# A change to a kernel

A Trainium2 kernel in raw Bass. Each change is traced through the code before it is run; then its result is given, and at the end why.

## The inputs

From the reference program:

~~~python
D_MODEL = 2048
BATCH = 1
SEQ = 256
DEPTH = 1
DEC_BATCH = 8
DEC_SEQ = 1
PAST_LEN = 2048
PAGE_SIZE = 128
D_MIX = D_MODEL
D_HGRN = D_MIX // 2
HGRN_DK = 128
HGRN_DV = 128
HGRN_HEADS = D_HGRN // HGRN_DV
D_FORGET = HGRN_HEADS * HGRN_DK
D_POOL = D_MIX - D_HGRN
POOL_WINDOWS = (2, 4, 8, 16)
N_POOL = len(POOL_WINDOWS)
D_PG = D_POOL // N_POOL
POOL_BUF = max(POOL_WINDOWS) - 1
D_IN = 2 * D_FORGET + 2 * D_HGRN + D_POOL
D_FF = -(-(8 * D_MODEL) // (3 * 256)) * 256
PLE_DIM = 256
CHUNK = 16
EPS = 1e-6
kernel_name = "hymba_hgrn2_multiscale_pool_decoder"
_drawn_inputs = setup_inputs
def setup_inputs(seed: int = 0) -> dict:
    key = jax.random.key(seed)
    ks = jax.random.split(key, 20)
    f32 = jnp.float32
    def nrm(k, shape, scale):
        return jax.random.normal(k, shape, f32) * scale
    def gain(k, shape):
        return 1.0 + 0.02 * jax.random.normal(k, shape, f32)
    return {
        'x_prompt': nrm(ks[0], (BATCH, SEQ, D_MODEL), 1.0),
        'x_sample': nrm(ks[1], (DEC_BATCH, DEC_SEQ, D_MODEL), 1.0),
        'state_hgrn': nrm(ks[2], (DEPTH, DEC_BATCH, HGRN_HEADS, HGRN_DK, HGRN_DV), 0.5),
        'state_pool': nrm(ks[3], (DEPTH, DEC_BATCH, POOL_BUF, D_POOL), 1.0),
        'p_prompt': nrm(ks[4], (DEPTH, BATCH, SEQ, PLE_DIM), 1.0),
        'p_sample': nrm(ks[5], (DEPTH, DEC_BATCH, DEC_SEQ, PLE_DIM), 1.0),
        'g_mix': gain(ks[6], (DEPTH, D_MODEL)),
        'w_in': nrm(ks[7], (DEPTH, D_MODEL, D_IN), D_MODEL ** -0.5),
        'lb_logits': nrm(ks[8], (DEPTH, D_FORGET), 0.5),
        'g_head': gain(ks[9], (DEPTH, HGRN_DV)),
        'w_pool': nrm(ks[10], (DEPTH, N_POOL, D_PG, D_PG), D_PG ** -0.5),
        'pool_scale': gain(ks[11], (DEPTH, D_POOL)),
        'w_out': nrm(ks[12], (DEPTH, D_MIX, D_MODEL), D_MIX ** -0.5),
        'g_ffn': gain(ks[13], (DEPTH, D_MODEL)),
        'w_gate_up': nrm(ks[14], (DEPTH, D_MODEL, 2 * D_FF), D_MODEL ** -0.5),
        'w_down': nrm(ks[15], (DEPTH, D_FF, D_MODEL), D_FF ** -0.5),
        'w_ple': nrm(ks[16], (DEPTH, PLE_DIM, D_MODEL), PLE_DIM ** -0.5),
        'g_ple': gain(ks[17], (DEPTH, D_MODEL)),
        'w_ple_gate': nrm(ks[18], (DEPTH, D_MODEL, D_MODEL), D_MODEL ** -0.5),
        'g_final': gain(ks[19], (D_MODEL,)),
    }
def setup_inputs(seed=0):
    import zlib
    import numpy as np
    out = dict(_drawn_inputs(seed))
    spreads = {}
    factors = {'g_head': 7.106, 'pool_scale': 5.444, 'g_ffn': 4.746, 'g_ple': 7.438, 'g_final': 2.91}
    for name, (base, spread) in spreads.items():
        noise = np.random.default_rng([zlib.crc32(name.encode()), seed]).standard_normal(out[name].shape)
        drawn = base * np.exp(spread * noise) if base else spread * noise
        out[name] = __import__('jax').numpy.asarray(drawn.astype(out[name].dtype))
    for name, factor in factors.items():
        out[name] = (out[name] * factor).astype(out[name].dtype)
    return out
~~~

## The kernel

This version passes the check below. Parts that the changes do not touch are left out, as marked.

~~~python
from contextlib import ExitStack
import numpy as np
import concourse.bass as bass
from concourse import mybir
ALU = mybir.AluOpType
ACT = mybir.ActivationFunctionType
F32 = mybir.dt.float32
F16 = mybir.dt.float16
U8 = mybir.dt.uint8
P = 128
D = 2048
KT = D // P
SEQ = 256
NSAMP = 8
TOK = SEQ + NSAMP
# ... lines 16 to 28 left out
TPG = COLS // P
RAW_SLOTS = 4
HL_SLOTS = 8
# ... lines 32 to 49 left out
                 narrow=False, by_block=False, tpg=TPG):
        self.dmas, self.narrow = dmas, narrow
        self.groups, self.bpg, self.closed, self.after_pad = groups, bpg, closed, after_pad
        self.vstep = vstep or bpg
        self.tpg = tpg
        self.b0 = prev.b_end if prev else 0
        self.v0 = prev.v_end if prev else 0
        self.t0 = prev.t_end if prev else 0
        self.a0 = prev.a_end if prev else 0
        self.l0 = list(prev.l_end) if prev else [0] * RAW_SLOTS
        self.b_end = self.b0 + groups * bpg
        self.v_end = self.v0 + groups * self.vstep
        closings = groups * (bpg if closed else 1)
        self.t_end = self.t0 + tpg * closings
        self.a_end = self.a0 + (0 if by_block else (TPG - 1) * (closings - narrow))
        self.per = [sum((self.v0 + j) % RAW_SLOTS == s for j in range(bpg)) for s in range(RAW_SLOTS)]
        self.l_end = [self.l0[s] + groups * self.per[s] * dmas for s in range(RAW_SLOTS)]
    def block(self, i, j):
        return i * self.bpg + (self.b0 + j)
    def raw_slot(self, j):
        return (self.v0 + j) % RAW_SLOTS
    def hl_slot(self, j, half=0):
        return (self.v0 + half * self.vstep + j) % HL_SLOTS
    def landed(self, i, j):
        s = self.raw_slot(j)
        own = sum(self.raw_slot(k) == s for k in range(j + 1))
        return i * (self.per[s] * self.dmas) + (self.l0[s] + own * self.dmas)
    def pad(self, i):
        return self.after_pad if isinstance(i, int) and i == 0 else self.vstep - self.bpg
    def raw_before(self, i, j):
        return RAW_SLOTS - (self.pad(i) if j < RAW_SLOTS - self.pad(i) else 0)
    def hl_before(self, i, j):
        return HL_SLOTS - (self.pad(i) if j < HL_SLOTS - self.pad(i) else 0)
    def tile(self, i, n, j=0):
        return (j * self.tpg if self.closed else i * self.tpg) + (self.t0 + n)
    def one_tile(self, i):
        return self.narrow and isinstance(i, int) and i == self.groups - 1
    def tile_done(self, i, n, j=0):
        if self.one_tile(i):
            return "used", self.block(i, 2 * n + 1) + 1
        if n == TPG - 1:
            return "used", self.block(i, j if self.closed else self.bpg - 1) + 1
        return "acc_done", (j if self.closed else i) * (TPG - 1) + (self.a0 + n + 1)
S_IN = Stage(None, 10, 8)
OUT_GROUPS = D // COLS
S_OUT_O, S_OUT_P = [], []
for _ in range(OUT_GROUPS - 1):
    S_OUT_O.append(Stage(S_OUT_O[-1] if S_OUT_O else S_IN, 1, 4))
S_POOL = Stage(S_OUT_O[-1], 1, 2, closed=True)
S_OUT_O.append(Stage(S_POOL, 1, 4))
for _ in range(OUT_GROUPS):
    S_OUT_P.append(Stage(S_OUT_P[-1] if S_OUT_P else S_OUT_O[-1], 1, 4))
S_PLE = Stage(S_OUT_P[-1], 1, 4, closed=True)
S_FFN0 = Stage(S_PLE, 1, 8, dmas=2)
S_FFN = Stage(S_FFN0, DFF // 256 - 1, 8, by_block=True)
S_DOWN = Stage(S_FFN, D // 256, FT // 4, vstep=FT // 4 + 1, by_block=True, tpg=2)
S_GATE = Stage(S_DOWN, 4, 8, after_pad=1, narrow=True)
NBLOCKS = S_GATE.b_end
SIG_FFN = 6 * TPG
SIG_GATE = SIG_FFN + 2 * (DFF // 256)
IN_COLS = (0, 2, 4, 1, 3, 5, 6, 7, 8, 9)
IN_KIND = ("q", "f", "v", "q", "f", "v", "g", "g", "u", "u")
IN_HALF = (0, 0, 0, 1, 1, 1, 0, 1, 0, 1)
IN_GATED = (0, 1, 3, 4, 6, 7)
IN_BLOCKS = S_IN.b_end
QUAD_AT = (17, 41)
SAMPLE_AT = (26, 38, 50, 58)
BUF_AT, U_LAST_AT, OSS_AT = 44, (73, 81), 71
RMS_AT, ROOT_AT, SAMPLE_ROOT_AT = 64, 65, 72
O_NORM_AT, O_MIX_AT, SAMPLE_MIX_AT = (66, 67, 69, 71), (68, 70, 72, 74), 75
WINDOW_AT = (75, 77, 82, 84)
PD_HI_AT, PD_LO_AT = 86, 88
X_TURN_AT, X_LOAD_AT, PT_AT, CONST_AT = 42, 16, 16, 8
X_FIRST = 27
VEC_K, EXP_K = 8, 10
FFN_SPLITS = (6, 9, 12)
HALF_T = TOK // 2
FAST_PAIRS = (0, 1)
NPAIRS = len(FAST_PAIRS)
DOWN_PAIRS = (2, 4, 6, 8)
# ... lines 130 to 136 stand in the diff
MIX_BLOCKS = [(S_IN, b // 8, b % 8) for b in range(IN_BLOCKS)]
MIX_BLOCKS += [(st, 0, j) for st in S_OUT_O[:-1] for j in range(4)]
POOL_AT = len(MIX_BLOCKS)
MIX_BLOCKS += [(S_POOL, 0, j) for j in range(2)]
MIX_BLOCKS += [(st, 0, j) for st in S_OUT_O[-1:] + S_OUT_P for j in range(4)]
MIX_END = len(MIX_BLOCKS)
MIX_BLOCKS += [(S_PLE, 0, j) for j in range(4)]
JOBS = [("xs", "dve"), ("xq", "dve"), ("vec", "dve")]
JOBS += [(f"n1_{k}", "dve") for k in range(KT)]
for _b in range(MIX_END):
    if _b == PT_AT:
        JOBS += [(f"pt_{k}", "dve") for k in range(2)]
    for _c in range(QUADS):
        _r = _b - QUAD_AT[_c]
        if _r == 0:
            JOBS += [(f"dg_{_c}_{a}", "dve") for a in range(2)]
        elif _r in range(2, 16, 2):
            JOBS += [(f"lv_{_c}_{_r // 2 - 1}", "dve")]
        elif _r in (9, 11):
            JOBS += [(f"vt_{2 * _c + (_r - 9) // 2}", "act")]
        elif _r == 16:
            JOBS += [(f"cr_{_c}", "act")]
        elif _r in (18, 19):
            JOBS += [(f"ks_{2 * _c + _r - 18}", "act")]
        elif _r in (20, 21):
            JOBS += [(f"o_{2 * _c + _r - 20}", "act")]
        elif _r == 22:
            JOBS += [(f"sf_{_c}", "act")]
    for _p in range(PAIRS):
        _r = _b - SAMPLE_AT[_p]
        if _r == 0:
            JOBS += [(f"kv_{_p}", "act")]
        elif _r in (2, 4):
            JOBS += [(f"ou_{_p}_{_r - 2 + j}", "dve") for j in range(2)]
        elif _r == 10:
            JOBS += [(f"os_{_p}", "dve")]
    if _b == BUF_AT:
        JOBS += [("sb", "dve")]
    if _b in U_LAST_AT:
        JOBS += [(f"ut_{U_LAST_AT.index(_b)}", "act")]
    if _b == OSS_AT:
        JOBS += [("oss", "dve")]
    if _b in O_MIX_AT:
        JOBS += [(f"ot_{O_MIX_AT.index(_b)}", "dve")]
JOBS += [("hs", "dve"), ("hb", "dve"), ("es", "dve")]
Y_GROUPS = (range(0, 4), range(4, 8), range(8, 12))
Y_AT = (1, 3, 5)
for _c in range(3):
    JOBS += [(f"yp_{_c}_0", "dve"), (f"yp_{_c}_1", "act")]
JOBS += [("ya", "dve"), ("yp_3_1", "act"), ("yq", "act"), ("yb", "dve"), ("yp_3_0", "act")]
Y_LATE, Y_CUT, Y_EARLY = 12 * P, 6 * P, 8 * P
LATE_TILES = (2, 3)
LATE_COLS, LAST_COLS = slice(P, TOK), slice(0, P)
SUMS_BEHIND, LAST_TURNS_BEHIND = 30, 8
JOB = {name: n for n, (name, _) in enumerate(JOBS)}
JOB_BANKS = 4
MASKS = P + 2 * (P - 2)
def job_value(name):
    return JOB[name] + 1
def drained_value(n):
    return sum(e == JOBS[n][1] for _, e in JOBS[:n + 1])
def drain_of(name):
    return JOBS[JOB[name]][1], drained_value(JOB[name])
def build(nc, io):
    with ExitStack() as ctx:
        def sb(name, shape, dt=F32):
            return ctx.enter_context(nc.sbuf_tensor(name, shape, dt))
        def sem(name):
            return ctx.enter_context(nc.semaphore(name))
        raw = sb("raw", [P, RAW_SLOTS, BLOCK_KT * COLS])
        hl = sb("hl", [P, 2, HL_SLOTS * BLOCK_KT * COLS], F16)
        hi, lo = (hl[:, n, :].rearrange("p (s c) -> p s c", s=HL_SLOTS) for n in range(2))
        nrm = sb("nrm", [P, KT * TOK])
        mix = sb("mix", [P, KT * TOK])
        xe = sb("xe", [P, 3 * D])
        big = sb("big", [P, 6 * HEADS * TOK])
        hid = sb("hid", [P, KT * TOK])
        n_hi = nrm[:, 0:KT * TOK // 2].bitcast(F16).rearrange("p (k t) -> p k t", t=TOK)
        n_lo = nrm[:, KT * TOK // 2:].bitcast(F16).rearrange("p (k t) -> p k t", t=TOK)
        m_hi = mix[:, 0:KT * TOK // 2].bitcast(F16).rearrange("p (k t) -> p k t", t=TOK)
# ... lines 217 to 308 left out
        idle16 = hi[:, HL_SLOTS - 1, 0:TOK]
        acc = ctx.enter_context(nc.psum_tensor("acc", [P, TPG, 512], F32))
        wrk = ctx.enter_context(nc.psum_tensor("wrk", [P, JOB_BANKS, 512], F32))
        es_bank = JOB["es"] % JOB_BANKS
        third = [wrk[:, (es_bank + n) % JOB_BANKS, :] for n in (1, 2)]
        class Sums:
            def __init__(self, half, last=False):
                self.pair = acc[:, 2 * half:2 * half + 2, 0:TOK]
                self.a, self.b, self.c = acc[:, 2 * half, :], acc[:, 2 * half + 1, :], third[half]
# ... lines 318 to 328 left out
        job_done = sem("job_done")
# ... lines 330 to 339 left out
        n_hi_ready, n_ready, n_odd = sem("n_hi_ready"), sem("n_ready"), sem("n_odd")
# ... lines 341 to 360 left out
        def y_bank(eng, name):
            eng.wait_ge(job_done, job_value(name))
            return wrk[:, JOB[name] % JOB_BANKS, :]
# ... lines 364 to 503 left out
        def _(act):
# ... lines 505 to 511 left out
            def gates(st, i, ns, c, j=0, reuse=False):
                for n in ns:
# ... lines 514 to 516 left out
                    if st is S_IN and IN_KIND[i] == "f":
                        head, tail, smp = pieces(gate_t[:, n, :])
                        nc.scalar.activation(head, acc[:, n, 0:P], ACT.Sigmoid, scale=c)
                        nc.scalar.activation(backwards(tail), acc[:, n, P:SEQ], ACT.Sigmoid, scale=c)
                        nc.scalar.activation(smp, acc[:, n, SEQ:TOK], ACT.Sigmoid, scale=c).then_inc(gate_ready, 1)
                        continue
                    nc.scalar.activation(gate_t[:, n, :], acc[:, n, 0:TOK], ACT.Sigmoid, scale=c).then_inc(gate_ready, 1)
# ... lines 524 to 561 left out
            for k in range(KT):
# ... lines 563 to 571 left out
                nc.scalar.activation(n_hi[:, k, 0:SEQ], wrk[:, JOB[f"n1_{k}"] % JOB_BANKS, 0:SEQ], ACT.Copy,
                                     scale=gm8[:, k:k + 1]).then_inc(n_hi_ready, 1)
            def evict_in(i):
# ... lines 575 to 580 left out
                for n in range(TPG):
                    wait_tile(act, S_IN, i, n)
                    if IN_KIND[i] == "v":
                        head, tail, smp = pieces(v_all[:, TPG * IN_HALF[i] + n, :])
                        nc.scalar.activation(head, acc[:, n, 0:P], ACT.Copy, scale=C_N)
                        nc.scalar.activation(backwards(tail), acc[:, n, P:SEQ], ACT.Copy, scale=C_N)
                        nc.scalar.activation(smp, acc[:, n, SEQ:TOK], ACT.Copy, scale=C_N).then_inc(acc_free, 1)
                        continue
                    nc.scalar.activation(dst[:, TPG * IN_HALF[i] + n, :], acc[:, n, 0:TOK], ACT.Copy, scale=C_N)\
# ... lines 590 to 604 left out
            def quad_part(c, r):
                if r in range(0, 14, 2):
                    pack_keys(c, r // 2)
                if r in (9, 11):
                    name = f"vt_{2 * c + (r - 9) // 2}"
                    wait_job(name)
                    nc.scalar.activation(v_tok[:, r - 9:r - 7], wrk[:, JOB[name] % JOB_BANKS, :]
                                         .rearrange("p (h a v) -> p h a v", h=2, a=2), ACT.Copy).then_inc(drained["act"], 1)
                elif r == 16:
                    wait_job(f"cr_{c}")
                    nc.scalar.activation(scores[:, 2], wrk[:, JOB[f"cr_{c}"] % JOB_BANKS, :]
                                         .rearrange("p (h t) -> p h t", h=4), ACT.Copy).then_inc(drained["act"], 1)
                elif r in (18, 19):
                    name = f"ks_{2 * c + r - 18}"
                    wait_job(name)
                    nc.scalar.activation(k_end_tok[:, 2 * r - 36:2 * r - 34], wrk[:, JOB[name] % JOB_BANKS, :]
                                         .rearrange("p (h a v) -> p h a v", h=2, a=2), ACT.Copy).then_inc(drained["act"], 1)
                elif r in (20, 21):
# ... lines 623 to 626 left out
                    o_ps = wrk[:, JOB[f"o_{p}"] % JOB_BANKS, :].rearrange("p (h a v) -> p h a v", h=2, a=2)
# ... lines 628 to 632 left out
                elif r == 22:
# ... lines 634 to 636 left out
                    nc.scalar.activation(s_final[:], wrk[:, JOB[f"sf_{c}"] % JOB_BANKS, :]
# ... lines 638 to 641 left out
            def sample_part(p, r):
                if r == 0:
# ... lines 644 to 646 left out
                    nc.scalar.activation(kv_smp, wrk[:, JOB[f"kv_{p}"] % JOB_BANKS, :].bitcast(F16)
# ... lines 648 to 659 left out
            def pooled(j):
                for n in range(TPG):
                    wait_tile(act, S_POOL, 0, n, j)
                    k = TPG * j + n
                    nc.scalar.activation(m_hi[:, 8 + k, :], acc[:, n, 0:TOK], ACT.Copy, scale=ps8[:, k:k + 1])\
# ... lines 665 to 670 left out
            for b in range(MIX_END):
# ... lines 672 to 684 left out
                if b in U_LAST_AT:
                    n = U_LAST_AT.index(b)
                    wait_job(f"ut_{n}")
                    nc.scalar.activation(u_last[:, n * 512:(n + 1) * 512],
                                         wrk[0:POOL_BUF + NSAMP, JOB[f"ut_{n}"] % JOB_BANKS, :], ACT.Copy)\
# ... lines 690 to 705 left out
            for j in range(4):
                if j < 3:
                    split(S_FFN0, 0, j)
                for n in range(TPG):
                    wait_tile(act, S_PLE, 0, n, j)
                    nc.scalar.activation(e_all[:, TPG * j + n, :], acc[:, n, 0:TOK], ACT.Copy, scale=C_N)\
# ... lines 712 to 729 left out
            def ffn_group(i, nxt, i_nxt):
# ... lines 731 to 735 left out
                for n in range(2):
                    nc.scalar.activation(gate_t[:, n, :], acc[:, n, 0:TOK], ACT.Sigmoid, scale=C_FFN).then_inc(gate_ready, 1)
# ... lines 738 to 781 left out
            def late_sigmoid(n, cols, value):
                act.wait_ge(tail_acc, value)
                src = acc[:, late_bank(n, cols), cols]
# ... lines 785 to 812 left out
        def _(dve):
# ... lines 814 to 857 left out
            def bank(name):
                return wrk[:, JOB[name] % JOB_BANKS, :]
            nc.vector.memset(idle16, 0.0).then_inc(idle_ready, 1)
# ... lines 861 to 945 left out
            def evict_in(i):
# ... lines 947 to 949 left out
                for n in range(TPG):
# ... lines 951 to 956 left out
                    elif IN_KIND[i] == "q":
                        head, tail, smp = pieces(q_all[:, k, :])
                        for dst, src, gate in zip((head, backwards(tail), smp), pieces(acc[:, n, :]), pieces(gate_t[:, n, :])):
                            last = stt(dst, src, C_N * QSCALE, gate, ALU.mult, ALU.mult)
                        last.then_inc(acc_free, 1)
                    else:
                        stt(sg_all[:, k, :], acc[:, n, 0:TOK], C_N, gate_t[:, n, :], ALU.mult, ALU.mult).then_inc(acc_free, 1)
# ... lines 964 to 1108 left out
            def pooled(j):
                for n in range(TPG):
                    k = TPG * j + n
                    dve.wait_ge(mix_hi, PAIRS + k + 1)
                    stt(m_lo[:, 8 + k, :], acc[:, n, 0:TOK], ps8[:, k:k + 1], m_hi[:, 8 + k, :],
                        ALU.mult, ALU.subtract).then_inc(acc_free, 1)
            def out_tiles(st, i):
                for n in range(TPG):
                    wait_tile(dve, st, 0, n)
                    h = h_all[:, i * TPG + n, :]
                    stt(h, acc[:, n, 0:TOK], C_N, h, ALU.mult, ALU.add).then_inc(acc_free, 1)
# ... lines 1120 to 1228 left out
            def gate_ffn(g):
                dve.wait_ge(gate_ready, g * 2 + (SIG_FFN + 2))
                stt(tg32[:], acc[:, 0:2, 0:TOK], C_FFN, gate_t[:, 0:2, :], ALU.mult, ALU.mult).then_inc(acc_free, 2)
            def evac_ffn0():
                gate_ffn(0)
                dve.wait_ge(acc_free, S_FFN0.tile(0, 2))
                for n in range(2):
                    wait_tile(dve, S_FFN0, 0, 2 + n)
                    last = stt(a32[:, n, :], acc[:, 2 + n, 0:TOK], C_FFN, tg32[:, n, :], ALU.mult, ALU.mult)
# ... lines 1238 to 1536 left out
            dve.wait_ge(tail_chain, 6)
            late_gain(3, slice(P, SEQ))
            tt(h_smp.rearrange("p (b k) -> p b k", k=KT), h_all[:, :, SEQ:TOK].rearrange("p k b -> p b k"),
               g_fin.unsqueeze(1).to_broadcast([P, NSAMP, KT]), ALU.mult).then_inc(hg_part, 1)
            late_rstd("ya", 7, 2, slice(1, 3), 1)
            dve.wait_ge(drained["act"], drain_of("yp_2_1")[1])
            scaled(1, slice(0, Y_EARLY))
            scaled(1, slice(Y_EARLY, Y_LATE))
            late_tile(2, LAST_COLS, 3, 8, True)
            late_gain(2, LAST_COLS)
            late_tile(3, LAST_COLS, 4, 12, False)
            late_gain(3, LAST_COLS)
            late_rstd("yb", 8, 1, slice(0, 1), 2)
            dve.wait_ge(drained["dve"], drain_of("yp_2_0")[1])
            scaled(0, slice(0, Y_CUT))
            scaled(0, slice(Y_CUT, Y_LATE))
        @block.tensor
        def _(pe):
            mm = nc.tensor.matmul
            def first_block(small):
                for kk in range(BLOCK_KT):
                    pe.wait_ge(drained["dve"], drain_of(f"n1_{kk}")[1])
                    for n in range(TPG):
                        out, cols = acc[:, n, 0:TOK], slice(kk * COLS + n * P, kk * COLS + (n + 1) * P)
                        mm(out, hi[:, 0, cols], n_hi[:, kk, :], start=kk == 0, stop=False)
                        mm(out, hi[:, 0, cols], n_lo[:, kk, :], start=False, stop=False)
                        last = mm(out, lo[:, 0, cols], n_hi[:, kk, :], start=False, stop=False)
                        if kk:
                            next(small, None)
                last.then_inc(used, 1)
                for _ in small:
                    pass
            def stream(st, i, x_hi, x_lo, ready=None, layout=None, sigmoid_frees=False, woven=None, blocks=None):
                for j in range(blocks or st.bpg):
                    pe.wait_ge(lo_done, st.block(i, j) + 1)
                    if ready:
                        ready(j)
                    small = woven(j) if woven else iter(())
                    narrow = st.one_tile(i)
                    if st is S_IN and j == 0 and i == 0:
                        first_block(small)
                        continue
                    for n in (j // 2,) if narrow else range(TPG):
                        if j == 0 or st.closed or (narrow and j % 2 == 0):
                            t = st.tile(i, n, j)
                            if st is S_IN and IN_KIND[i - 1] == "f":
                                pe.wait_ge(gate_ready, TPG * IN_GATED.index(i - 1) + n + 1)
                            elif sigmoid_frees:
                                pe.wait_ge(gate_ready, t - (S_GATE.t0 - SIG_GATE) - (TPG - 1))
                            elif not (isinstance(t, int) and t < TPG):
                                pe.wait_ge(acc_free, t - (TPG - 1))
                        out = acc[:, n, 0:TOK]
                        for kk in range(8 if narrow else BLOCK_KT):
                            at, kt = layout(j, n, kk) if layout else (kk * COLS + n * P, BLOCK_KT * j + kk)
                            if narrow:
                                at, kt = kk * P, 8 * (j % 2) + kk
                            wh = hi[:, st.hl_slot(j), at:at + P]
                            wl = lo[:, st.hl_slot(j), at:at + P]
                            first = kk == 0 and (j == 0 or st.closed)
                            final = kk == BLOCK_KT - 1 and (j == st.bpg - 1 or st.closed)
                            if narrow:
                                first, final = kk == 0 and j % 2 == 0, kk == 7 and j % 2 == 1
                            mm(out, wh, x_hi[:, kt, :], start=first, stop=False)
                            next(small, None)
                            mm(out, wh, x_lo[:, kt, :], start=False, stop=False)
                            next(small, None)
                            last = mm(out, wl, x_hi[:, kt, :], start=False, stop=final)
                            if narrow:
                                if kk == 7:
                                    last.then_inc(used, 1)
                            elif kk == BLOCK_KT - 1:
                                if n == TPG - 1:
                                    last.then_inc(used, 1)
                                elif final:
                                    last.then_inc(acc_done, 1)
                            next(small, None)
                    for _ in small:
                        pass
            def job(name):
                n = JOB[name]
# ... lines 1617 to 1625 stand in the diff
            pe.wait_ge(x_in[2], 16)
            out = job("xs")
            for k in range(KT):
                last = nc.tensor.transpose(out[:, k * NSAMP:(k + 1) * NSAMP], x_smp[:, k * P:(k + 1) * P],
                                           ident[0:NSAMP, 0:NSAMP])
            last.then_inc(job_done, 1)
            idle_matmuls(IDLE_MMS[1])
            pe.wait_ge(const_ready, 1)
            pe.wait_ge(xq_ready, 1)
            mm(job("xq")[:, 0:NSAMP], ones[:], xs_ssq, start=True, stop=True).then_inc(job_done, 1)
            idle_matmuls(IDLE_MMS[2])
            pe.wait_ge(v_in, 16 * len(VEC_ROWS))
            nc.tensor.transpose(job("vec")[:, 0:NVEC], vec_rows, ident[0:NVEC, 0:NVEC]).then_inc(job_done, 1)
            idle_matmuls(IDLE_MMS[3])
            pe.wait_ge(mean_ready, 1)
            idle_matmuls(IDLE_MMS[4])
            pe.wait_ge(rs0_ready, 1)
            idle_matmuls(IDLE_MMS[5])
            def n_features(k):
                out = job(f"n1_{k}")
                if k % 4 == 0:
                    pe.wait_ge(xn_ready, 1 + k // 4)
                    pe.wait_ge(xn_act, 1 + k // 4)
                nc.tensor.transpose(out[:, 0:P], xn_tok[:, 0, k * P:(k + 1) * P], ident[:])
                yield
                nc.tensor.transpose(out[:, P:SEQ], xn_tok[:, 1, k * P:(k + 1) * P], ident[:]).then_inc(job_done, 1)
                yield
# ... lines 1653 to 1658 stand in the diff
                else:
                    pe.wait_ge(drained["dve"], drain_of(f"n1_{2 * j + 1}")[1])
            def first_jobs(j):
                for k in (2 * j + 4, 2 * j + 5):
                    if k < KT:
                        yield from n_features(k)
            stream(S_IN, 0, n_hi, n_lo, ready=first_ready, woven=first_jobs)
            def ple_features():
                pe.wait_ge(p_in, 32)
                outs = [job(f"pt_{k}") for k in range(2)]
                for k, out in enumerate(outs):
                    for a in range(2):
                        nc.tensor.transpose(out[:, a * P:(a + 1) * P], ple_tok[:, a, k * P:(k + 1) * P], ident[:])
                        yield
                for k, out in enumerate(outs):
                    nc.tensor.transpose(out[:, SEQ:TOK], ple_smp[:, k * P:(k + 1) * P], ident[0:NSAMP, 0:NSAMP])\
                        .then_inc(job_done, 1)
                yield
            def sample_kv(p):
                pe.wait_ge(kv4_ready, p // 2 + 1)
                out = job(f"kv_{p}").bitcast(F16)
                for n in range(8):
                    at = 16 * (p % 2) + 4 * (n % 4)
                    last = nc.tensor.transpose(out[:, n * P:(n + 1) * P],
                                               kv_wide[p // 2][:, n // 4, at:at + 4, :].rearrange("p c r -> p (c r)"),
                                               ident16[:])
                    if n == 7:
                        last.then_inc(job_done, 1)
                    yield
            def prompt_v(p):
                out = job(f"vt_{p}")
                for n in range(4):
                    last = nc.tensor.transpose(out[:, n * P:(n + 1) * P],
                                               v_all[:, 2 * p + n // 2, (n % 2) * P:(n % 2 + 1) * P], ident[:])
                    if n == 3:
                        last.then_inc(job_done, 1)
                    yield
            def outer(p, bs):
                if bs[0] == 0:
                    pe.wait_ge(drained["act"], drain_of(f"kv_{p}")[1])
                for bb in bs:
                    out = job(f"ou_{p}_{bb}")
                    rows = slice(32 * bb, 32 * bb + 4)
                    for n in range(4):
                        last = mm(out[:, n * P:(n + 1) * P], kv_smp[rows, 0, n // 2, n % 2, :],
                                  kv_smp[rows, 1, n // 2, n % 2, :], start=True, stop=True)
                    last.then_inc(job_done, 1)
            def diagonal(c):
                pe.wait_ge(acc_free, TPG * (3 * c + 2))
                for a in range(2):
                    out = job(f"dg_{c}_{a}")
                    for h in range(4):
                        s = slice(a * P, (a + 1) * P)
                        last = mm(out[:, h * P:(h + 1) * P], k_all[:, 4 * c + h, s], q_all[:, 4 * c + h, s],
                                  start=True, stop=True)
                        if h == 3:
                            last.then_inc(job_done, 1)
                        yield
            def level_scores(c, l):
                out = job(f"lv_{c}_{l}")
                pe.wait_ge(lev_ready, 16 * c + 1 + 2 * l)
                pe.wait_ge(packed, 7 * c + l + 1)
                size = 1 << l
                for h in range(4):
                    q = q_all[:, 4 * c + h, 0:SEQ]
                    right = bass.AP(q.tensor, q.offset + size, [list(q.ap[0]), [P - size, 2], [2 * size, P >> (l + 1)], [1, size]])
                    last = mm(out[:, h * P:(h + 1) * P].rearrange("p (a n k) -> p a n k", a=2, k=size), k_pack[:, h, :], right,
                              start=True, stop=True)
                    if h == 3:
                        last.then_inc(job_done, 1)
                    yield
            def cross_scores(c):
                out = job(f"cr_{c}")
                pe.wait_ge(lev_ready, 16 * c + 15)
                for h in range(4):
                    last = mm(out[:, h * P:(h + 1) * P], k_all[:, 4 * c + h, 0:P], q_all[:, 4 * c + h, P:SEQ],
                              start=True, stop=True)
                    if h == 3:
                        last.then_inc(job_done, 1)
                    yield
# ... lines 1739 to 1911 left out
            def ffn_block(i, j):
# ... lines 1913 to 1915 left out
                for m in range(2):
# ... lines 1917 to 1920 left out
                    out = acc[:, 2 * up + m, 0:TOK]
# ... lines 1922 to 2001 left out
            def late_pass(n, cols, small):
                out = acc[:, late_bank(n, cols), cols]
# ... lines 2004 to 2101 left out
~~~

## The check

Each version is built for the chip and then run in the instruction-level simulator with its race detector on. The run must end, and the outputs must be finite and agree with the reference within bounds. A version can fail by a data race, a semaphore race, a deadlock, NaN or inf, wrong values, a read of memory that it has not written, or a refusal by the build. The simulator fills memory that was never written with NaN and refuses most reads of bytes that still belong to an earlier tile.

## Change 1, to the kernel above

~~~diff
--- before.py
+++ after.py
@@ -130,7 +130,7 @@
 DOWN_T = ((0, 8), (8, 10), (10, 12), (12, 13), (13, 14), (14, 15), (15, 16))
 T_SOON, T_LATE = (1, 3), (0, 2, 4, 5, 6)
 DOWN_SUMS = 3 * len(DOWN_PAIRS)
-IDLE_MMS = (37, 9, 2, 10, 6, 3)
+IDLE_MMS = (41, 10, 3, 11, 10, 6, 8)
 HALF_D = D // 2
 EARLY_SPLITS = (2, 4, 6, 8, 10, 12, 14)
 X_SCALED = 4
@@ -1617,9 +1617,9 @@
                 if n >= JOB_BANKS:
                     pe.wait_ge(drained[JOBS[n - JOB_BANKS][1]], drained_value(n - JOB_BANKS))
                 return wrk[:, n % JOB_BANKS, :]
-            def idle_matmuls(n):
+            def idle_matmuls(n, out=wrk[:, JOB_BANKS - 1, 0:TOK]):
                 for _ in range(n):
-                    mm(wrk[:, JOB_BANKS - 1, 0:TOK], idle16[:, 0:P], idle16, start=True, stop=True)
+                    mm(out, idle16[:, 0:P], idle16, start=True, stop=True)
             pe.wait_ge(idle_ready, 1)
             idle_matmuls(IDLE_MMS[0])
             pe.wait_ge(id_in, 16)
@@ -1653,6 +1653,7 @@
             for k in range(4):
                 for _ in n_features(k):
                     pass
+            idle_matmuls(IDLE_MMS[6], acc[:, TPG - 1, 0:TOK])
             def first_ready(j):
                 if j == 0:
                     pe.wait_ge(ns_ready, 1)
~~~

### Trace

1. Hunks in order.
 - `IDLE_MMS` goes from six counts to seven: (41, 10, 3, 11, 10, 6, 8).
 - `idle_matmuls` gains a parameter `out`, whose default is the old target, `wrk` bank 3, columns 0:264.
 - After the loop over `n_features(0..3)`, eight idle matmuls write `acc[:, TPG - 1, 0:TOK]`. They read `idle16`, which is `hi` slot 7. No semaphore is added.

2. Indices and legality. The printed calls use `IDLE_MMS[0]` to `[5]`, and the new one uses `[6]`, so the tuple is long enough. The default `wrk[:, JOB_BANKS - 1, 0:TOK]` is evaluated at the `def`, after `wrk` exists. D_IN is 5120 over ten groups, so COLS = 512 and TPG = 4. Thus `acc` has four banks, and with the four of `wrk` the eight PSUM banks are filled. The new output is 264 fp32, or 1056 bytes, inside the one 2 KiB bank 3 of `acc`. The operands are fp16 [128,128] and [128,264], the same as in the earlier idle calls.

3. The larger counts on `wrk` bank 3. Jobs xs, xq and vec are numbers 0, 1, 2 and use banks 0, 1, 2. `n1_0` is number 3, the first to use bank 3. All six old calls stand before the `n1_0` transpose, so none of the added ones writes over a job. The job's own transposes then write columns 0:P and P:SEQ, and neither accumulates. No printed engine reads bank 3 before `n1_0` signals `job_done`. The new call at the seventh place could not have used this bank, since `n1_0` may still be undrained there; its explicit target is a different bank.

4. Does the zero product in `acc` bank 3 corrupt the first group? The next PE user is `first_block`: at kk=0, n=3, `mm(out, hi[:, 0, cols], n_hi[:, kk, :], start=kk == 0, stop=False)`. With start true it clears the written bits of the bank and overwrites columns 0:264, the same span. The kk=0 products with `n_lo` and `lo`, then kk=1 to 3, accumulate on that. The Trainium skill's PSUM page says that matmuls start and complete in program order and their writes land in issue order, so the eight idle writes precede the real one.

5. Does another engine touch `acc` bank 3 in that window? The first printed readers are the evictions in `evict_in(0)`, after `wait_tile(..., S_IN, i, n)`. For n=3, `tile_done` gives ("used", block(0, 7)+1) = used ≥ 8, long after. The `Sums` views name `acc`, but their uses are left out; the names around them belong to the tail. The printed code shows no early scratch write in `acc`.

6. Is `idle16` still zero and unraced when the new call reads it? The write is `nc.vector.memset(idle16, 0.0).then_inc(idle_ready, 1)`, and `pe.wait_ge(idle_ready, 1)` comes first. The next writer is the split of a weight block into hi slot 7: S_IN has v0=0, so `hl_slot(7)` = 7, block 7. Previously the last PE read of the slot stood before `n1_0`; now it stands after `n1_3` and before `n1_4`. The split must therefore follow a signal of `n1_4` or later.

7. Trace that ordering. `n1_4` is yielded by `first_jobs(0)`, inside block 0, after the eight idle matmuls; its `job_done` increment fires on completion, hence after them. ScalarE turns out `n_hi[:, k, 0:SEQ]` in `for k in range(KT)`, and `EARLY_SPLITS = (2, 4, 6, 8, 10, 12, 14)` spaces seven splits by that k. With blocks taken in order, the seventh is block 6 or 7, so block 7 is reached at k=14 or later, behind job `n1_13`. `n1_13` is issued at j=4. The split's own lines are left out, so that engine assignment is not shown. The margin from `n1_4` to `n1_13` is wide.

8. Could the delay lock anything? The new call waits on nothing. `n_features(3)` has signalled before it, so drains of n1_0 to n1_3 go on. `n1_4` waits for the drain of number 7-4=3, `n1_0`, which does not depend on the idle work. No semaphore total moves, so no wait sees a different increment.

9. Weighing. The extra matmuls keep the array busy and alter no value. The riskiest new access is the late read of `idle16` in `hi` slot 7, ordered ahead of block 7's split by PE order and the later `n1_k` jobs. The `acc` bank 3 write is closed by `start=kk == 0`. The unseen split lines leave a small chance of a data race. The forecast is a pass.

Verdict before the run: it passes the check (chance of passing: 92 in 100).

### Result

The version passed the check. It also gave the right result on a Trainium2 chip.

## Why change 1 passed

A near version failed with a data race:

~~~text
PsumBankConflict: PSUM bank conflict (core 0): Activation READ(wrk) and the earlier PE WRITE(wrk) both use PSUM bank 7, partitions 0-31, and nothing orders them: the earlier instruction is PE instruction #115 and engine Activation is only synchronized with PE instructions through #101.
Prior Instruction I-4876 :  PE Matmult out=[dt.float32@wrk_set+1536:[[2048, 128], [1, 264]]] in=[dt.float16@hl_set+7168:[[16384, 128], [1, 264]], dt.float16@hl_set+7168:[[16384, 128], [1, 128]]] start_tensor_calc=True stop_tensor_calc=True tile_size=(128, 128) tile_position=(0, 0) 
[cut]
~~~

From that version to this one:

~~~diff
--- before.py
+++ after.py
@@ -1618,7 +1618,7 @@
                     pe.wait_ge(drained[JOBS[n - JOB_BANKS][1]], drained_value(n - JOB_BANKS))
                 return wrk[:, n % JOB_BANKS, :]
-            def idle_matmuls(n):
+            def idle_matmuls(n, out=wrk[:, JOB_BANKS - 1, 0:TOK]):
                 for _ in range(n):
-                    mm(wrk[:, JOB_BANKS - 1, 0:TOK], idle16[:, 0:P], idle16, start=True, stop=True)
+                    mm(out, idle16[:, 0:P], idle16, start=True, stop=True)
             pe.wait_ge(idle_ready, 1)
             idle_matmuls(IDLE_MMS[0])
@@ -1654,5 +1654,5 @@
                 for _ in n_features(k):
                     pass
-            idle_matmuls(IDLE_MMS[6])
+            idle_matmuls(IDLE_MMS[6], acc[:, TPG - 1, 0:TOK])
             def first_ready(j):
                 if j == 0:
~~~

The weak point is the seventh idle call, of eight matmuls, placed after the transposes of `n1_0` to `n1_3`. Job `n1_0` is number 3, so it lives in `wrk` bank 3, the default target of `idle_matmuls`. It has signalled `job_done`, but its readers may still be at work. PE first waits for that drain in `first_block`, by `drain_of(f"n1_{kk}")` at kk=0, which comes after this call; `job("n1_4")` waits for it again.

The near version wrote there. Its message shows `wrk_set+1536`, which is 3 × 512, PSUM bank 7. Assuming this version's counts, the order fits exactly: 81 idle matmuls, 16 + 1 + 1 early operations and the two `n1_0` transposes make 101. The other three jobs make 107, and eight idle matmuls make 115. ScalarE, synchronised through #101, was therefore reading `n1_0`, most likely by `nc.scalar.activation(n_hi[:, k, 0:SEQ], ...)`.

The passing version passes `acc[:, TPG - 1, 0:TOK]`. No printed reader touches that bank before input group 0 is finished, and `first_block` overwrites the same columns with `start=kk == 0`. PE writes land in issue order (PSUM page). The deciding rule, that two engines on one bank need an order, comes from that page and the message. The earlier six calls keep bank 3 safely, as they precede `n1_0`.

The trace in hindsight. Step 3 decided it: it saw that `n1_0` "may still be undrained", exactly the near version's fault, and that the explicit target avoids it. Steps 4 and 5 closed the new bank.

Step 4 is false in "then kk=1 to 3": eight blocks cover `KT` = 16, so `BLOCK_KT` is 2 and only kk=1 follows. The slot offset 7168 = 7 × 1024 in the message agrees. The conclusion stands.

Step 7 rested on left-out split lines, guessing from `EARLY_SPLITS`. The pass settles that doubt about `idle16` for the simulator, and also the unseen early uses of `acc` in step 5. The chip run gave the right result.

To carry over. When warm-up matmuls are added at a later point of a kernel, check whether their dummy PSUM bank has meanwhile become a live job's bank whose readers PE has not yet waited for, and whether the next real matmul on the bank chosen starts with an overwrite.
